# A change to a kernel

A Trainium2 kernel in raw Bass. Each change is traced through the code before it is run; then its result is given, and at the end why.

## The inputs

From the reference program:

~~~python
D_MODEL = 2048
BATCH = 1
SEQ = 256
DEPTH = 1
DEC_BATCH = 8
DEC_SEQ = 4
PAST_LEN = 256
PAGE_SIZE = 128
N_HEADS = 16
HEAD_DIM = 64
D_ATTN = N_HEADS * HEAD_DIM
D_CONV = 1024
CONV_W = 3
D_FF = ((8 * D_MODEL // 3 + 255) // 256) * 256
Q_BLOCK = 128
RMS_EPS = 1e-6
ATTN_SCALE = HEAD_DIM ** -0.5
FORGET_BIAS_INIT = 4.0
IN_SIZES = (D_ATTN, D_ATTN, D_ATTN, N_HEADS, D_CONV, D_CONV, D_CONV, D_MODEL, D_MODEL)
N_IN = sum(IN_SIZES)
kernel_name = "fox_shortconv_gated_hybrid_step"
_drawn_inputs = setup_inputs
def setup_inputs(seed: int = 0) -> dict:
    key = jax.random.key(seed)
    ks = jax.random.split(key, 24)
    n_pages = PAST_LEN // PAGE_SIZE
    n_pool = (DEC_BATCH * n_pages * 5) // 4
    nrm = lambda k, shape, s=1.0: jax.random.normal(k, shape, jnp.float32) * s
    page_table = jax.random.permutation(ks[0], n_pool)[:DEC_BATCH * n_pages]
    page_table = page_table.reshape(DEC_BATCH, n_pages).astype(jnp.int32)
    return {
        "x_prompt": nrm(ks[1], (BATCH, SEQ, D_MODEL)),
        "x_sample": nrm(ks[2], (DEC_BATCH, DEC_SEQ, D_MODEL)),
        "cache_k": nrm(ks[3], (DEPTH, n_pool, PAGE_SIZE, N_HEADS, HEAD_DIM)),
        "cache_v": nrm(ks[4], (DEPTH, n_pool, PAGE_SIZE, N_HEADS, HEAD_DIM)),
        "cache_logf": jax.nn.log_sigmoid(FORGET_BIAS_INIT + nrm(ks[5], (DEPTH, n_pool, PAGE_SIZE, N_HEADS), 0.5)),
        "state_conv": nrm(ks[6], (DEPTH, DEC_BATCH, CONV_W - 1, D_CONV)),
        "page_table": page_table,
        "c_prompt": nrm(ks[7], (BATCH, D_MODEL)),
        "c_sample": nrm(ks[8], (DEC_BATCH, D_MODEL)),
        "w_ada": nrm(ks[9], (DEPTH, D_MODEL, 6 * D_MODEL), 0.5 * D_MODEL ** -0.5),
        "b_ada": nrm(ks[10], (DEPTH, 6 * D_MODEL), 0.02),
        "g_pre1": 1.0 + nrm(ks[11], (DEPTH, D_MODEL), 0.02),
        "w_in": nrm(ks[12], (DEPTH, D_MODEL, N_IN), D_MODEL ** -0.5),
        "b_f": FORGET_BIAS_INIT + nrm(ks[13], (DEPTH, N_HEADS), 0.5),
        "w_conv": nrm(ks[14], (DEPTH, CONV_W, D_CONV), CONV_W ** -0.5),
        "w_oa": nrm(ks[15], (DEPTH, D_ATTN, D_MODEL), D_ATTN ** -0.5),
        "w_ob": nrm(ks[16], (DEPTH, D_CONV, D_MODEL), D_CONV ** -0.5),
        "w_o": nrm(ks[17], (DEPTH, D_MODEL, D_MODEL), D_MODEL ** -0.5),
        "g_post1": 1.0 + nrm(ks[18], (DEPTH, D_MODEL), 0.02),
        "g_pre2": 1.0 + nrm(ks[19], (DEPTH, D_MODEL), 0.02),
        "w_ffn_in": nrm(ks[20], (DEPTH, D_MODEL, 2 * D_FF), D_MODEL ** -0.5),
        "w_ffn_out": nrm(ks[21], (DEPTH, D_FF, D_MODEL), D_FF ** -0.5),
        "g_post2": 1.0 + nrm(ks[22], (DEPTH, D_MODEL), 0.02),
    }
def setup_inputs(seed=0):
    import zlib
    import numpy as np
    out = dict(_drawn_inputs(seed))
    spreads = {}
    factors = {'cache_logf': 8.0, 'g_post1': 8.0, 'g_pre2': 23.221, 'g_post2': 33.091}
    for name, (base, spread) in spreads.items():
        noise = np.random.default_rng([zlib.crc32(name.encode()), seed]).standard_normal(out[name].shape)
        drawn = base * np.exp(spread * noise) if base else spread * noise
        out[name] = __import__('jax').numpy.asarray(drawn.astype(out[name].dtype))
    for name, factor in factors.items():
        out[name] = (out[name] * factor).astype(out[name].dtype)
    return out
~~~

## The kernel

This version passes the check below. Parts that the changes do not touch are left out, as marked.

~~~python
from contextlib import ExitStack, contextmanager
import numpy as np
import concourse.bass as bass
import concourse.mybir as mybir
from concourse.alu_op_type import AluOpType as ALU
F32 = mybir.dt.float32
F32R = mybir.dt.float32r
I32 = mybir.dt.int32
ACT = mybir.ActivationFunctionType
AX = mybir.AxisListType
P = 128
EPS = 1e-6
MASKED = -1e30
RAW = 4
SPLIT = 2
SK = 4
SN = 512
MT = SN // P
class Own:
    def __init__(self, eng, sem):
        self.eng, self.sem, self.n, self.turn = eng, sem, 0, 0
    def mark(self, ins):
        ins.then_inc(self.sem, 1)
        self.n += 1
    def step(self):
        self.eng.sem_inc(self.sem, 1)
        self.n += 1
    def wait(self, n=None):
        self.eng.wait_ge(self.sem, (self.n if n is None else n) + self.turn)
# ... lines 30 to 38 left out
def layer(nc, x_prompt, x_sample, cache_k, cache_v, cache_logf, state_conv, page_table, c_prompt,
# ... lines 40 to 42 left out
    _, TP, D = x_prompt.shape
    SB, ST, _ = x_sample.shape
    TS = SB * ST
    NT = TP + TS
    _, POOL, PAGE, H, DH = cache_k.shape
    NPG = page_table.shape[1]
    DA = H * DH
    DC = w_conv.shape[2]
    CW = w_conv.shape[1]
# ... lines 52 to 54 left out
    KC = DC // P
# ... lines 56 to 59 left out
    PAST = NPG * PAGE
# ... lines 61 to 63 left out
    CF = 3 * DA
    CU = CF + H
    CB, CC = CU + DC, CU + 2 * DC
    CGA = CU + 3 * DC
    CGB = CGA + D
    HALVES = DC // SN
    PER_HALF = 3 * KT // SK
    HALF = SK // 2
    X_DVE = 10
    EARLY = 4
    N_UCB = 0
    N_QKV = N_UCB + EARLY + HALVES * PER_HALF
    N_MIX = N_QKV + HALVES * PER_HALF
    MIXES = D // SN
    PER_MIX = 2 * (KT // SK) + 2 * (KA // SK)
    N_O = N_MIX + MIXES * PER_MIX
    PER_O = KT // SK
    N_F1 = N_O + MIXES * PER_O
    F1S = DFF // SN
# ... lines 83 to 94 stand in the diff
    G_F2 = G_F1 + 2 * F1S
    G_END = G_F2 + MIXES
    BT = KT - MT
    R_PAGES = N_MIX // RAW
    PAGE_TURNS = SB // 2
    R_MIX = R_PAGES + NPG * PAGE_TURNS
    R_O = R_MIX + MIXES * PER_MIX // RAW
    R_F1 = R_O + MIXES * PER_O // RAW
    R_F2 = R_F1 + F1S * PER_F1 // RAW
    SPARE = 2
    ADA_G = NMOD * D // SN + SPARE
    ADA_FIRST = 2 * D // SN + SPARE
    ADA_AT = (0, 2, 5, 7, 10, 12, 15, 17)
    QKV = HALVES * PER_HALF
    A_B1 = ADA_FIRST
# ... lines 110 to 116 left out
    PIECE = 2
# ... lines 118 to 132 left out
    with ctx:
        def sem(name):
            return ctx.enter_context(nc.semaphore(name))
        base = -(-nc.sbuf_base // 64) * 64
        at = [base]
        def place(name, shape, dt=F32, where=None):
            size = 4 * int(np.prod(shape[1:]))
            if where is None:
                where = at[0]
                at[0] += -(-size // 32) * 32
            assert where % 32 == 0, name
            return nc.alloc_sbuf_tensor_at(name, shape, dt, offset=where)
# ... lines 145 to 173 left out
        a_hi = place("a_hi", [P, KT, NT], F32R)
        a_lo = place("a_lo", [P, KT, NT], F32R)
        R = at[0]
# ... lines 177 to 179 left out
        ada = [place(f"ada{s}", [P, SK, SN], where=R + s * SK * SN * 4) for s in range(RAW)]
        o_qkv = R + RAW * SK * SN * 4
# ... lines 182 to 184 left out
        yT = place("yT", [P, KC, NT], where=o_qkv + 3 * B_ACT8)
# ... lines 186 to 192 left out
        assert D * 4 + 1024 + DC * 4 + 3 * P * 4 + KT * NC * 4 <= KT * NT * 4
# ... lines 194 to 196 left out
        xn = [place(f"xn{j}", [P, SK, NT], where=o_qkv + j * SK * NT * 4) for j in range(2)]
        o = o_qkv
        z_p = place("z_p", [P, KC, CW - 1 + TP], where=o); o += KC * (CW - 1 + TP) * 4
        z_s = place("z_s", [P, KC, SB, CW - 1 + ST], where=o); o += KC * SB * (CW - 1 + ST) * 4
        u_t = place("u_t", [P, MT, NT], where=o); o += MT * NT * 4
        conv = place("conv", [P, MT, NT], where=o); o += MT * NT * 4
        acc_C = place("acc_C", [P, MT, NT], where=o - MT * NT * 4)
# ... lines 204 to 211 stand in the diff
        wf = place("wf", [P, KT, H], where=o); o += KT * H * 4
        assert o <= o_qkv + 3 * B_ACT8
        z_end = place("z_end", [P, KC, 2 + 2 * SB], where=tail)
        z_rows = place("z_rows", [2 + 2 * SB, DC], where=tail + 576)
        assert tail + 576 + DC * 4 <= top
        o_hi = place("o_hi", [P, KA, NT], F32R, where=R)
# ... lines 218 to 220 left out
        after = place("after", [P, P], where=R + 3 * DA * 4 + TP * 4)
        suf = [place(f"suf{j}", [P, SB * NPG // 2, CT, 2, 4 * ST], where=x)
               for j, x in ((0, R + 3 * DA * 4 + (TP + P) * 4), (1, tail))]
        assert 3 * DA * 4 + (TP + P) * 4 + SB * NPG * P * 2 <= 2 * B_ACT8 and tail + SB * NPG * P * 2 <= top
# ... lines 225 to 264 left out
        bank = [ctx.enter_context(nc.psum_tensor(f"bank{b}", [P, 512], F32)) for b in range(8)]
        s_c, s_rows, s_bf, s_x, s_wf, s_table, s_lfc = (sem(n) for n in (
            "c_in", "rows_in", "bf_in", "x_in", "wf_in", "table_in", "lfc_in"))
        raw_full = [sem(f"raw_full{s}") for s in range(RAW)]
        ada_full = [sem(f"ada_full{s}") for s in range(RAW)]
        ada_right = [sem(f"ada_right{s}") for s in range(RAW)]
        ada_t_full = [sem(f"ada_t_full{s}") for s in range(RAW)]
        s_out, s_kout = sem("out_done"), sem("kout_done")
        raw_turn, mm_turn, ada_turn, bank_turn = (sem(n) for n in (
            "raw_turn", "mm_turn", "ada_turn", "bank_turn"))
        hi_done = sem("hi_done")
        act_hi, act_lo = sem("act_hi"), sem("act_lo")
        consts, c_sigm, c_silu, cT_ps, cT_ready = (sem(n) for n in (
            "consts", "c_sigm", "c_silu", "cT_ps", "cT_ready"))
        rows_ps, vec_ready, x_ps = sem("rows_ps"), sem("vec_ready"), sem("x_ps")
        ada_copied, ada_T, ada_mods = (sem(n) for n in ("ada_copied", "ada_T", "ada_mods"))
        sq_done, sqr_done, ms_ps, ms_done, root_done, x1_done, x1A_done, f_done = (sem(n) for n in (
            "sq_done", "sqr_done", "ms_ps", "ms_done", "root_done", "x1_done", "x1A_done", "f_done"))
        rstd_ready, eps_done = sem("rstd_ready"), sem("eps_done")
        sumsq_done, diag_done, diag_ps = sem("sumsq_done"), sem("diag_done"), sem("diag_ps")
        x_upd, x_early, early_lo, x_act = sem("x_upd"), sem("x_early"), sem("early_lo"), sem("x_act")
        gate_done, m_done = sem("gate_done"), sem("m_done")
        f_ps, f_z, f_ln, f_lf, lfr_ps, lfr_done, cum_ps, cum_done = (sem(n) for n in (
            "f_ps", "f_z", "f_ln", "f_lf", "lfr_ps", "lfr_done", "cum_ps", "cum_done"))
# ... lines 289 to 295 stand in the diff
            sem(n) for n in ("S_ps", "S_max", "S_exp", "S_norm", "PT_ps", "PT_out", "O_ps", "O_hi", "O_lo"))
        sK_ps, sK_a, sK_d, sK_new, sQ, sS_ps, sS_max, sS_exp, sS_norm, sP_ps, sP_out, sO_sb, sOT, sO_hi, sO_lo = (
            sem(n) for n in ("sK_ps", "sK_a", "sK_d", "sK_new", "sQ", "sS_ps", "sS_max", "sS_exp", "sS_norm",
                             "sP_ps", "sP_out", "sO_sb", "sOT", "sO_hi", "sO_lo"))
        page_used = sem("page_used")
        y_ps, y_out, y_out_d, s_yout = sem("y_ps"), sem("y_out"), sem("y_out_d"), sem("yout_done")
        own_act, own_dve, own_pool, own_sp = sem("own_act"), sem("own_dve"), sem("own_pool"), sem("own_sp")
        def slots(w):
            return w[0].rearrange("(q a p) n -> q p a n", a=SK, p=P)
        wv_ada, wv_in, wv_oa, wv_ob, wv_o, wv_f1, wv_f2 = map(
            slots, (w_ada, w_in, w_oa, w_ob, w_o, w_ffn_in, w_ffn_out))
        def early_cols(v):
            return slice(v % 2 * (SN // 2), (v % 2 + 1) * (SN // 2))
        def x_copied(kt):
# ... lines 310 to 316 stand in the diff
            return (n - EARLY) % CUT, SK * ((n - EARLY) // CUT), SK
        def row_tile(n):
            name, half, b = ROWS[n]
            at_ = slice(512 * half, 512 * half + 512)
            if name == "k":
                return k_rows[0:min(P, NT - b * P), b, at_]
            return v_rows[half][:, b, :] if b < 2 else v_new[:, at_]
        def copy_row(eng, copy, n):
            dst = row_tile(n)
            eng.wait_ge(rowT_ps, n + 1)
            copy(dst, bank[ROW_BANK[n]][0:dst.shape[0], :]).then_inc((rowT_a, rowT_d)[n % 2], 1)
# ... lines 328 to 335 left out
        def _(sp):
            def load_ada(m, s, src, ring=ada):
                sp.wait_ge(ada_turn, m + 1)
                sp.dma_start(ring[s][:, :, :], src).then_inc(ada_full[s], 16)
            def load_w(n, s, src):
                sp.wait_ge(raw_turn, n + 1)
                sp.dma_start(raw[s][:, :, :], src).then_inc(raw_full[s], 16)
            def load_first(v):
                if v < 2 * SPARE:
                    col = (1 - v % 2) * D + v // 2 * (SN // 2)
                    for q in range(SK):
                        if v >= SPARE:
                            sp.wait_ge(ada_turn, SK * (v - 1) + q + 1)
                        sp.dma_start(ada[q][:, :, early_cols(v)],
                                     wv_ada[q, :, :, col:col + SN // 2]).then_inc((ada_full, ada_right)[v % 2][q], 16)
# ... lines 351 to 354 left out
            def load_rounds(n0, n1):
                for n in range(n0, n1):
                    c, k0, kn = round_of(n)
                    cols = slice(round_cols[c], round_cols[c] + SN)
                    if kn == SK:
                        load_w(N_UCB + n, n % RAW, wv_in[k0 // SK, :, :, cols])
                    else:
                        sp.wait_ge(raw_turn, N_UCB + n + 1)
                        sp.dma_start(raw[n % RAW][:, 0:kn, :],
                                     wv_early[k0 // kn, :, :, cols]).then_inc(raw_full[n % RAW], 16)
            for b in range(2):
                sp.dma_start(x_rows[:, b, :], x_prompt[0, b * P:b * P + P, :]).then_inc(s_x, 16)
            sp.dma_start(x_rows[0:TS, 2, :], x_sample.rearrange("s t n -> (s t) n")).then_inc(s_x, 16)
            load_first(0)
            load_rounds(0, 1)
            load_first(1)
# ... lines 371 to 394 stand in the diff
                if u - 1 in ADA_AT:
                    ga = A_QKV + ADA_AT.index(u - 1)
                    for q in range(SK):
                        load_ada(SK * ga + q, q, wv_ada[q, :, :, (ga - SPARE) * SN:(ga - SPARE + 1) * SN])
            sp.wait_ge(s_table, 16)
            def load_mix(i, t):
# ... lines 401 to 404 left out
                if t < 4:
                    src = wv_in[t, :, :, bass.ds(CGA + i * SN, SN)]
# ... lines 407 to 412 left out
                if t in (4, 10):
                    sp.wait_ge(raw_turn, N_MIX + PER_MIX * i + t + 1)
                    sp.sem_inc(own_sp, 1)
# ... lines 416 to 452 left out
            with sp.Fori(0, O_ADA) as i:
                load_o(i)
                sp.wait_ge(mm_turn, MT * (SPLIT + N_O))
# ... lines 456 to 459 left out
            def load_t(q):
                sp.dma_start(ada_t[q][:, :, :],
                             wv_ada[q, :, :, (ADA_T + 1 - SPARE) * SN:(ADA_T + 2 - SPARE) * SN]).then_inc(ada_t_full[q], 16)
# ... lines 463 to 477 left out
            sp.wait_ge(mm_turn, MT * (SPLIT + N_F1))
# ... lines 479 to 494 left out
        def _(pe):
            def product(n, first, last, G, kt0, hi, lo, buf, between=None, inside=None, tiles=SK):
                pe.wait_ge(raw_turn, RAW + n + 1)
                for mt in range(MT):
                    if mt == 2 and between is not None:
                        ada_transpose(between)
                    if inside is not None:
                        inside(mt)
                    if first:
                        pe.wait_ge(bank_turn, BT + MT * G + mt + 1)
                    cols = slice(mt * P, mt * P + P)
                    for a in range(tiles):
                        acc, kt = bank[mt][:, 0:NT], kt0 + a
                        pe.matmul(acc, w_hi[buf][:, a, cols], lo[:, kt, :], start=first and a == 0, stop=False)
                        pe.matmul(acc, w_hi[buf][:, a, cols], hi[:, kt, :], start=False, stop=False)
                        mm = pe.matmul(acc, w_lo[buf][:, a, cols], hi[:, kt, :], start=False,
                                       stop=last and a == tiles - 1)
                    mm.then_inc(mm_turn, 1)
# ... lines 513 to 519 left out
            def ada_transpose(g, tiles=MT):
                pe.wait_ge(ada_copied, g + 2)
                pe.wait_ge(ada_mods, g + 1)
                for m in range(tiles):
                    mm = pe.transpose(bank[5][:, m * P:m * P + P], ada_sb[:, m * P:m * P + P], ident[:, :])
                mm.then_inc(ada_T, 1)
            pe.sem_inc(mm_turn, MT * SPLIT)
            pe.sem_inc(ada_turn, RAW)
            pe.sem_inc(ada_T, 1)
# ... lines 529 to 555 left out
            def ada_group(g, ring=ada, late=0):
                pe.wait_ge(ada_copied, g + 1)
                for q in range(SK):
                    ada_slot(q, g + 1 - SPARE - late, ring)
            def round_product(n, between=None, inside=None):
                c, k0, kn = round_of(n)
                if n < EARLY:
                    pe.wait_ge(early_lo, 1)
                else:
                    pe.wait_ge(act_lo, k0 // SK + 1)
                product(N_UCB + n, True, True, G_UCB + n, k0, a_hi, a_lo, n % SPLIT, between, inside, kn)
# ... lines 567 to 594 left out
            round_product(0)
            round_product(1)
# ... lines 597 to 599 left out
            def fourth_visit(mt):
                if mt == 2:
                    ada_transpose(2, HALF)
                    pe.wait_ge(ada_copied, 4)
                    for q in range(SK):
                        early_slot(q, 3)
                if mt == 3:
# ... lines 607 to 616 stand in the diff
            keep_warm(4)
            for c in (1, 2):
                n = EARLY + CUT * c
                v = 2 * c + 4
                round_product(n)
                round_product(n + 1)
                ada_group(v)
# ... lines 624 to 643 stand in the diff
                    for a in range(SK):
                        mm = pe.matmul(bank[6][32 * a:32 * a + H, 0:NT], wf[:, k0 + a, :],
                                       part[:, k0 + a, :].bitcast(F32), start=k0 == 0 and part is a_lo,
                                       stop=k0 == KT - SK and part is a_hi, tile_position=(0, 32 * a))
            mm.then_inc(f_ps, 1)
            def turn_z():
                pe.wait_ge(z_ready, 1)
                pe.wait_ge(f_z, 1)
                for kt in range(KC):
                    mm = pe.transpose(bank[6 + kt // 4][0:2 + 2 * SB, (kt % 4) * P:(kt % 4) * P + P],
                                      z_end[:, kt, :], ident[:, :])
# ... lines 655 to 713 left out
            def first_rows(mt):
# ... lines 715 to 720 left out
                if mt == 3:
                    pe.wait_ge(bank_turn, BT + MT * (G_QKV + 4))
                    turn_rows(6)
                    turn_rows(7)
            for u in range(QKV):
# ... lines 726 to 736 left out
                if u == 19:
# ... lines 738 to 740 left out
                    pe.wait_ge(bank_turn, BT + MT * (G_QKV + 3))
# ... lines 742 to 745 left out
                if u == 21:
                    pe.wait_ge(sufT_done, 1)
                    pe.wait_ge(bank_turn, BT + MT * (G_QKV + 6))
# ... lines 749 to 828 left out
            def turn_o(s):
# ... lines 830 to 837 left out
                pe.transpose(bank[6][:, 2 * P - 2 * ST:3 * P - 2 * ST], o_s[:, P:2 * P], ident[:, :]).then_inc(sOT, 1)
            pe.wait_ge(bank_turn, BT + MT * G_MIX + 2)
# ... lines 840 to 844 left out
            pe.wait_ge(bank_turn, BT + MT * (G_MIX + 1))
# ... lines 846 to 967 left out
        def _(act):
            own = Own(act, own_act)
            act.sem_inc(ada_copied, 1)
            def split_hi(n, s, use, buf):
                act.wait_ge(raw_full[s], 16 * use)
                act.wait_ge(mm_turn, MT * n + MT)
                nc.scalar.copy(w_hi[buf][:, :, :], raw[s][:, :, :]).then_inc(hi_done, 1)
            def groups_done(n, mt):
                act.wait_ge(mm_turn, MT * SPLIT + MT * n + mt + 1)
# ... lines 977 to 991 left out
            def copy_ada(g, cols=SN):
                act.wait_ge(ada_turn, RAW + SK * g + SK)
                act.wait_ge(ada_T, g + 1)
                nc.scalar.copy(ada_sb[:, 0:cols], bank[4][:, 0:cols]).then_inc(ada_copied, 1)
            def split_act(src, kt, dst, kd, tiles=SK):
                nc.scalar.copy(dst[:, kd:kd + tiles, :], src[:, bass.ds(kt, tiles), :]).then_inc(act_hi, 1)
# ... lines 998 to 1026 left out
            def split_round(n):
                if n >= 2 * EARLY:
                    split_hi(N_UCB + n, n % RAW, n // RAW + 1, n % SPLIT)
                    return
                act.wait_ge(raw_full[n % RAW], 16 * (n // RAW + 1))
                act.wait_ge(mm_turn, MT * (N_UCB + n) + MT)
                nc.scalar.copy(w_hi[n % SPLIT][:, 0:HALF, :], raw[n % RAW][:, 0:HALF, :]).then_inc(hi_done, 1)
            def first_round(n, m0=0, m1=MT):
                if n == 2 * EARLY:
                    act.wait_ge(bank_turn, BT + MT * (G_UCB + n + 1))
                for mt in range(m0, m1):
                    groups_done(N_UCB + n, mt)
                    nc.scalar.copy(acc_half[round_of(n)[0]][:, mt, :], bank[mt][:, 0:NT]).then_inc(bank_turn, 1)
            first_root()
            def copy_x(kt):
                act.wait_ge(x_ps, kt + 1)
                nc.scalar.copy(xT[:, kt, :], bank[kt % 4][:, 0:NT]).then_inc(x_act, 1)
# ... lines 1044 to 1047 left out
            copy_ada(1, SN // 2)
# ... lines 1049 to 1051 left out
            split_round(1)
            first_round(0)
            split_round(2)
            first_round(1)
            split_round(3)
            copy_ada(2, SN // 2)
            first_round(2, 0, 2)
            copy_ada(3, SN // 2)
            first_round(2, 2)
# ... lines 1061 to 1074 stand in the diff
                split_round(n + 3)
                copy_ada(2 * c + 4)
                split_round(n + 4)
                split_round(n + 5)
# ... lines 1079 to 1096 stand in the diff
            nc.scalar.activation(lfe[:, :], lfe[:, :], ACT.Ln, bias=1.0).then_inc(f_ln, 1)
            act.wait_ge(z_ready, 1)
            def evict(u, mt):
                n, t = N_QKV + u, u % PER_HALF
                dst = (qT, kT, vT)[t // 4][:, 4 * (u // PER_HALF) + mt, :]
                groups_done(n, mt)
                if t // 4 == 0:
                    nc.scalar.mul(dst, bank[mt][:, 0:NT], SCALE).then_inc(bank_turn, 1)
                else:
                    nc.scalar.copy(dst, bank[mt][:, 0:NT]).then_inc(bank_turn, 1)
# ... lines 1107 to 1114 left out
            def new_keys(j):
                nc.scalar.copy(KTs[j][:, :, PAST:KEYS], kT[:, :, TP:NT]).then_inc(sK_new, 1)
            for u in range(QKV):
# ... lines 1118 to 1124 left out
                if u == 21:
                    act.wait_ge(sufT_ps, 1)
                    act.wait_ge(fixed, 1)
                    for b in range(4):
                        ins = nc.scalar.copy(bias_s[:, 2 * b:2 * b + 2, 0:PAST],
                                             bank[4 + b][:, :].rearrange("p (s n) -> p s n", s=2))
                    ins.then_inc(sufT_done, 1)
# ... lines 1132 to 1144 left out
                elif u % 4 == 3:
                    if u == 3:
                        act.wait_ge(y_made, 1)
# ... lines 1148 to 1158 left out
            def copy_pT(s, j):
# ... lines 1160 to 1162 left out
                nc.scalar.copy(pT_p[j][:, :], bank[(2, 7)[j]][:, 0:3 * P]).then_inc(PT_out, 1)
# ... lines 1164 to 1167 left out
            def copy_pT_s(s):
# ... lines 1169 to 1174 left out
                nc.scalar.copy(pT_s[0:TS, PAST:PAST + P], bank[4][0:TS, PAST:PAST + P]).then_inc(sP_out, 1)
            def copy_o_s(s):
# ... lines 1177 to 1181 left out
                nc.scalar.copy(o_s[:, :], bank[5][:, 0:2 * P]).then_inc(sO_sb, 1)
            def pair_hi(s):
# ... lines 1184 to 1186 left out
                nc.scalar.copy(o_hi[:, s, 0:TP], bank[3][:, 0:TP]).then_inc(O_hi, 1)
            def sample_hi(s):
# ... lines 1189 to 1191 left out
                for e in range(2):
                    rows, src = sample_out(e)
                    ins = nc.scalar.copy(sample_cols(o_hi, rows, s), src)
                ins.then_inc(sO_hi, 1)
# ... lines 1196 to 1208 left out
            for s in range(1, SB):
                copy_pT_s(s - 1)
                exp_head(s, 1)
                if s == SB - 1:
                    nc.scalar.copy(w_hi[0][:, HALF:SK, :], raw[0][:, HALF:SK, :]).then_inc(hi_done, 1)
# ... lines 1214 to 1231 left out
            def split_m(c):
                act.wait_ge(mm_turn, MT * (SPLIT + N_O - PER_MIX // 2 + c + 1))
                act.wait_ge(m_done, c + 2)
                split_act(m_T, SK * c, a_hi, SK * c)
            def mix_turn(i, last, first=False):
                for t in range(PER_MIX):
# ... lines 1238 to 1246 left out
                    if t in (3, 9):
                        if t == 9:
                            act.wait_ge(m_done, i + 1)
                        for mt in range(MT):
                            groups_done(n, mt)
                            nc.scalar.activation((gate_a if t == 3 else gate_b)[:, mt, :], bank[mt][:, 0:NT],
                                                 ACT.Sigmoid).then_inc(bank_turn, 1)
# ... lines 1254 to 1260 left out
            def gated(dst, n, i, done):
                for mt in range(MT):
# ... lines 1263 to 1269 left out
                    nc.scalar.copy(dst[:, kt, TP:NT].rearrange("p a n -> p (a n)"),
                                   bank[mt][:, TP:NT]).then_inc(bank_turn, 1)
# ... lines 1272 to 1293 left out
            def scale_x1(p):
                for kt in range(PIECE * p, PIECE * p + PIECE):
                    ins = nc.scalar.activation(x1A[:, kt, 0:TP], xT[:, kt, 0:TP], ACT.Identity,
                                               scale=modA[:, kt, 0:1])
                ins.then_inc(x1A_done, 1)
            def split_h2(p):
# ... lines 1300 to 1304 left out
                nc.scalar.copy(a_hi[:, k0:k0 + PIECE, TP:NT], x1A[:, k0:k0 + PIECE, TP:NT]).then_inc(act_hi, 1)
# ... lines 1306 to 1317 left out
            def f1_turn(i, ga=None, first=False, last=False):
                for t in range(PER_F1):
# ... lines 1320 to 1326 left out
                    if t == 3:
                        act.wait_ge(bank_turn, BT + MT * (G_F1 + 2 * i + 1))
# ... lines 1329 to 1339 left out
            def split_f1(t):
                act.wait_ge(mm_turn, MT * (SPLIT + N_F2 + t - RAW + 1))
                if t < 2:
                    act.wait_ge(bank_turn, BT + MT * (G_F1 + 2 * (t + 1) + 1))
# ... lines 1344 to 1360 left out
            for c in range(4):
                for b in range(3):
                    rows = min(P, NT - b * P)
                    if (c, b) != (3, 1):
                        act.wait_ge(y_ps, n + 1)
                        nc.scalar.copy(y_rows[0:rows, b, SN * c:SN * c + SN], bank[n % 4][0:rows, :]).then_inc(y_out, 1)
                    n += 1
        @block.vector
        def _(dve):
            own = Own(dve, own_dve)
            tt, ts, stt = nc.vector.tensor_tensor, nc.vector.tensor_scalar, nc.vector.scalar_tensor_tensor
# ... lines 1372 to 1375 left out
            def groups_done(n, mt):
                dve.wait_ge(mm_turn, MT * SPLIT + MT * n + mt + 1)
# ... lines 1378 to 1381 left out
            dve.sem_inc(raw_turn, RAW)
            dve.sem_inc(m_done, 1)
            dve.sem_inc(sqr_done, MT)
            dve.sem_inc(ada_mods, 1)
# ... lines 1386 to 1389 left out
            tt(cT[:, :, 0:NC], bank[6][:, 0:KT * NC].rearrange("p (k r) -> p k r", k=KT), c_sig[:, :, :],
               ALU.mult).then_inc(cT_ready, 1)
# ... lines 1392 to 1398 left out
            def copy_x(kt):
                dve.wait_ge(x_ps, kt + 1)
                nc.vector.tensor_copy(xT[:, kt, :], bank[kt % 4][:, 0:NT]).then_inc(bank_turn, 1)
            def refine_root(n):
# ... lines 1403 to 1408 left out
                stt(rstd[:, :], sq4[:, 0, :], 1.5, rstd[:, :], ALU.add, ALU.mult).then_inc(rstd_ready, 1)
                dve.wait_ge(rstd_ready, n)
            def first_root():
                dve.wait_ge(sumsq_done, 4)
                ts(small[:, 0:3], small[:, 12:15], 1.0 / D, EPS, ALU.mult, ALU.add).then_inc(ms_done, 1)
# ... lines 1414 to 1422 left out
                for b in range(3):
                    ins = ts(diag[:, b, :], ident[:, :], small[:, 6 + b:7 + b], None, ALU.mult)
                ins.then_inc(diag_done, 1)
# ... lines 1426 to 1434 left out
            def add_ada(n, g):
                dve.wait_ge(ada_T, n + 2)
                g = g - SPARE
                src = bank[5][:, :].rearrange("p (m j r) -> p m r j", m=MT, j=4)[:, :, 0:NC, :]
                nc.vector.tensor_reduce(mods[:, bass.ds(MT * g, MT), :], src, AX.X, ALU.add).then_inc(ada_mods, 1)
# ... lines 1440 to 1465 left out
            def prepare_shift(visit, c, a0=0, a1=SK):
# ... lines 1467 to 1470 left out
                ins = tt(v, v, cond(mods, k0, a1 - a0), ALU.add)
                if a1 < SK:
                    ins.then_inc(x_early, 1)
                    dve.wait_ge(x_early, 1)
                else:
                    ins.then_inc(x_upd, 1)
                    dve.wait_ge(x_upd, c + 1)
            def h_lo(c, h=None):
                k0 = SK * c
                for a0 in range(0, SK, PIECE) if h is None else (PIECE * h,):
# ... lines 1481 to 1484 left out
                    ins = tt(a_lo[:, k0 + a0:k0 + a0 + PIECE, TP:NT], xn[c % 2][:, a0:a0 + PIECE, TP:NT],
                             a_hi[:, k0 + a0:k0 + a0 + PIECE, TP:NT].bitcast(F32), ALU.subtract)
                ins.then_inc(early_lo if h == 0 else act_lo, 1)
            def add_first(v):
                add_ada(v, SPARE + (v - SPARE) // 2 + SK * (1 - v % 2))
# ... lines 1490 to 1494 left out
            def split_round(n):
                if n >= 2 * EARLY:
                    split_lo(N_UCB + n, n % RAW, n % SPLIT)
                    return
                dve.wait_ge(hi_done, N_UCB + n + 1)
                tt(w_lo[n % SPLIT][:, 0:HALF, :], raw[n % RAW][:, 0:HALF, :],
# ... lines 1501 to 1507 stand in the diff
                    tt(dst[:, mt, :], bank[mt][:, 0:NT], dst[:, mt, :], ALU.add).then_inc(bank_turn, 1)
            for kt in range(X_DVE):
                copy_x(kt)
            first_root()
            copy_rows_in()
            add_early(0)
            first_rstd()
            prepare_scale(0, 0, 0, HALF)
            split_round(0)
# ... lines 1517 to 1519 left out
            dve.sem_inc(bank_turn, KT - X_DVE)
            h_lo(0, 0)
            split_round(1)
            split_round(2)
            split_round(3)
            add_early(2)
            prepare_scale(2, 0, HALF, SK)
            add_early(3)
            prepare_shift(3, 0, HALF, SK)
            h_lo(0, 1)
            for n in range(EARLY, 2 * EARLY):
                split_round(n)
                if n > EARLY:
# ... lines 1533 to 1545 stand in the diff
                split_round(n + 2)
                later_round(n + 1)
                split_round(n + 3)
                add_first(2 * c + 4)
                later_round(n + 2)
                prepare_scale(2 * c + 4, c + 1)
                split_round(n + 4)
                later_round(n + 3)
# ... lines 1554 to 1562 stand in the diff
                                           st_T[:, :, :, :]))
            def make_z(half, u, C, n):
                dve.wait_ge(bank_turn, BT + MT * (G_UCB + n + 2))
                own.wait()
                for mt in range(MT):
                    kt = MT * half + mt
                    own.mark(tt(z_p[:, kt, CW - 1:CW - 1 + TP], C[:, mt, 0:TP], u[:, mt, 0:TP], ALU.mult))
                    own.mark(tt(z_s[:, kt, :, CW - 1:CW - 1 + ST], C[:, mt, TP:NT].rearrange("p (s t) -> p s t", s=SB),
                                u[:, mt, TP:NT].rearrange("p (s t) -> p s t", s=SB), ALU.mult))
                own.wait()
            def conv_taps(kt, mt, wc):
                c_p = conv[:, mt, 0:TP]
# ... lines 1575 to 1580 left out
                own.mark(ts(c_s, zs0, wc(0), None, ALU.mult))
                for tap in (1, 2):
                    zp, zs = z_at(tap)
                    own.wait()
                    own.mark(stt(c_p, zp, wc(tap), c_p, ALU.mult, ALU.add))
                    own.mark(stt(c_s, zs, wc(tap), c_s, ALU.mult, ALU.add))
            def conv_tile(half, mt):
                kt = MT * half + mt
                conv_taps(bass.ds(kt, 1), mt, lambda tap: vecT[:, 4 * KT + tap * KC + kt:4 * KT + tap * KC + kt + 1])
            n = EARLY + 3 * CUT
            later_round(n)
            split_round(n + 2)
# ... lines 1593 to 1621 stand in the diff
            for a in range(1, SK):
                own.wait()
                own.mark(tt(lfz[:, :], bank[6][32 * a:32 * a + H, 0:NT], lfz[:, :], ALU.add))
            own.wait()
            own.mark(ts(lfe[:, :], lfz[:, :], -1.0, None, ALU.mult))
            own.wait()
            tt(lfe[:, :], lfe[:, :], lfz[:, :], ALU.min).then_inc(f_z, 1)
# ... lines 1629 to 1634 left out
            def copy_lf():
                dve.wait_ge(lfr_ps, 1)
                for b in range(3):
                    rows = min(P, NT - b * P)
                    ins = nc.vector.tensor_copy(lfr[0:rows, b, :], bank[6][0:rows, H * b:H * b + H])
                ins.then_inc(lfr_done, 1)
# ... lines 1641 to 1648 left out
            def copy_sums():
# ... lines 1650 to 1652 left out
                for j in range(2):
                    rows = suf[j][:, :, :, 0, :].rearrange("p s c (q t) -> p (s c) q t", t=ST)
                    src = bank[7][:, n * j:n * j + n].rearrange("p (s q) -> p s q", q=4)
                    ins = nc.vector.tensor_copy(rows, src.unsqueeze(3).broadcast_to([P, n // 4, 4, ST]))
                ins.then_inc(suf_done, 1)
# ... lines 1658 to 1672 left out
                dve.sem_inc(cum_done, 1)
            def copy_KT(s, n):
# ... lines 1675 to 1677 left out
                if s == 0:
                    groups_done(N_QKV + QKV - 2, MT - 1)
# ... lines 1680 to 1683 left out
                nc.vector.tensor_copy(KTs[s % 2][:, 4:8, (n // 2) * P:(n // 2) * P + P],
                                      bank[5][:, :].rearrange("p (f n) -> p f n", f=4)).then_inc(sK_d, 1)
            for u in range(QKV):
                n = N_QKV + u
                if u < QKV - 1:
                    split_lo(n + 1, (u + 1) % RAW, (u + 1) % SPLIT)
                if u < 2:
# ... lines 1691 to 1700 stand in the diff
                if u - 1 in ADA_AT:
                    ga = A_QKV + ADA_AT.index(u - 1)
                    add_ada(ga, ga)
                if u == 1:
                    copy_z()
                if u == 4:
                    copy_lf()
                    new_sums()
                if u == 19:
                    dve.wait_ge(fixed, 1)
                    ts(newk[0:H, :], cq[:, :], -1.0, None, ALU.mult).then_inc(newk_ready, 1)
# ... lines 1712 to 1722 left out
            def max_head(s, j):
# ... lines 1724 to 1735 left out
                ts(small[:, 4 * j:4 * j + 2], small[:, 4 * j:4 * j + 2], -1.0, None, ALU.mult).then_inc(S_max, 1)
            def norm_head(s, j):
# ... lines 1738 to 1741 left out
                ts(s_p[j][:, P:3 * P], s_p[j][:, P:3 * P], small[:, 4 * j + 3:4 * j + 4], None,
                   ALU.mult).then_inc(S_norm, 1)
            def max_sample(s):
# ... lines 1745 to 1752 left out
                ts(small[:, 8:9], small[:, 8:9], -1.0, None, ALU.mult).then_inc(sS_max, 1)
            def norm_sample(s):
# ... lines 1755 to 1757 left out
                ts(s_s[:, :], s_s[:, :], small[:, 9:10], None, ALU.mult).then_inc(sS_norm, 1)
            def pair_lo(s):
# ... lines 1760 to 1762 left out
                tt(o_lo[:, s, 0:TP], bank[3][:, 0:TP], o_hi[:, s, 0:TP].bitcast(F32), ALU.subtract).then_inc(O_lo, 1)
            def sample_lo(s):
# ... lines 1765 to 1767 left out
                for e in range(2):
                    rows, src = sample_out(e)
                    ins = tt(sample_cols(o_lo, rows, s), src, sample_cols(o_hi, rows, s).bitcast(F32), ALU.subtract)
                ins.then_inc(sO_lo, 1)
# ... lines 1772 to 1796 left out
            def mix_turn(i, last, first=False):
                for t in range(PER_MIX):
# ... lines 1799 to 1805 left out
                    if t == 5:
                        for mt in range(MT):
                            groups_done(n, mt)
                            tt(m_T[:, bass.ds(MT * i + mt, 1), :].rearrange("p a n -> p (a n)"), bank[mt][:, 0:NT],
                               gate_a[:, mt, :], ALU.mult).then_inc(bank_turn, 1)
# ... lines 1811 to 1813 left out
                    if t == 11:
                        for mt in range(MT):
                            groups_done(n, mt)
                            tt(gate_b[:, mt, :], bank[mt][:, 0:NT], gate_b[:, mt, :], ALU.mult).then_inc(bank_turn, 1)
                        dve.wait_ge(bank_turn, BT + MT * (G_MIX + 4 * i + 3 + 2))
                        m = m_T[:, bass.ds(MT * i, MT), :]
                        tt(m, m, gate_b[:, :, :], ALU.add).then_inc(m_done, 1)
# ... lines 1821 to 1824 left out
            def add_square(mt, squares, sums):
                dve.wait_ge(sq_done, squares)
                dve.wait_ge(sqr_done, sums)
                tt(sqr[:, :], sqr[:, :], sq4[:, mt, :], ALU.add).then_inc(sqr_done, 1)
# ... lines 1829 to 1845 left out
            for t in range(PER_O):
                split_lo(N_O + PER_O * i + t + 1, (t + 1) % RAW, (t + 1) % SPLIT)
                if t == 1:
# ... lines 1849 to 1851 left out
                    dve.wait_ge(bank_turn, BT + MT * (G_O + i + 1))
# ... lines 1853 to 1858 left out
            def add_normed(src, done, before_last):
# ... lines 1860 to 1869 left out
                for p in range(PIECES):
                    more = times(p + 1) if p + 1 < PIECES else None
                    own.wait(scaled_to)
                    tt(piece(xT, p), piece(xT, p), piece(src, p), ALU.add).then_inc(done, 1)
                    scaled_to = more
            def h2_lo(p):
# ... lines 1876 to 1880 left out
                ins = tt(a_lo[:, k0:k0 + PIECE, TP:NT], x1A[:, k0:k0 + PIECE, TP:NT],
                         a_hi[:, k0:k0 + PIECE, TP:NT].bitcast(F32), ALU.subtract)
                if p % 2:
                    ins.then_inc(act_lo, 1)
            def last_r():
                dve.wait_ge(bank_turn, BT + MT * (G_F1 + 1))
# ... lines 1887 to 1895 left out
            def h2_times_rstd(p):
# ... lines 1897 to 1902 left out
                tt(v, v, mods[:, 3 * KT + k0:3 * KT + k0 + PIECE, 1:NC].unsqueeze(3).broadcast_to(
                    [P, PIECE, SB, ST]), ALU.add).then_inc(f_done, 1)
# ... lines 1905 to 1909 left out
            def f1_turn(i, first=False, last=False, ga=None):
                for t in range(PER_F1):
# ... lines 1912 to 1925 left out
                    if t == 3:
                        for mt in range(MT):
                            dve.wait_ge(gate_done, MT * i + mt + 1)
                            tt(sg[:, mt, :], bank[mt][:, 0:NT], sg[:, mt, :], ALU.mult).then_inc(bank_turn, 1)
# ... lines 1930 to 1932 left out
                    if t == 7:
                        for mt in range(MT):
                            groups_done(n, mt)
                            tt(hid[:, bass.ds(MT * i + mt, 1), :].rearrange("p a n -> p (a n)"),
                               bank[mt][:, 0:NT], sg[:, mt, :], ALU.mult).then_inc(bank_turn, 1)
# ... lines 1938 to 1966 left out
        def _(pool):
# ... lines 1968 to 2027 left out
            def samples_q(s):
                if s > 0:
                    pool.wait_ge(sS_ps, s)
                for e in range(2):
                    rows = slice(DH * e, DH * e + DH)
                    dst = q_bd[rows, :, :].rearrange("p c (r x) -> p c r x", r=2)[:, :, :, ST * e:ST * e + ST]
                    ins = g.tensor_copy(dst, sample_cols(qT, rows, s))
# ... lines 2035 to 2056 left out
def kernel(**inputs):
# ... lines 2058 to 2066 left out
    SB, ST, _ = arrays["in_x_sample"].shape
    L, _, _, H, DH = arrays["in_cache_k"].shape
    _, _, CP, DC = arrays["in_state_conv"].shape
# ... lines 2070 to 2076 left out
~~~

## The check

Each version is built for the chip and then run in the instruction-level simulator with its race detector on. The run must end, and the outputs must be finite and agree with the reference within bounds. A version can fail by a data race, a semaphore race, a deadlock, NaN or inf, wrong values, a read of memory that it has not written, or a refusal by the build. The simulator fills memory that was never written with NaN and refuses most reads of bytes that still belong to an earlier tile.

## Change 1, to the kernel above

~~~diff
--- before.py
+++ after.py
@@ -83,12 +83,11 @@
     PER_F1 = 2 * KT // SK
     N_F2 = N_F1 + F1S * PER_F1
     PER_F2 = 2 * (KF // SK)
-    CUT = 5
+    CUT = 6
     ROUNDS = EARLY + CUT * (KT // SK)
-    N_B1 = N_UCB + ROUNDS
+    assert N_UCB + ROUNDS == N_QKV
     G_UCB = 0
-    G_B1 = G_UCB + ROUNDS
-    G_QKV = G_B1 + 1
+    G_QKV = G_UCB + ROUNDS
     G_MIX = G_QKV + 3 * HALVES
     G_O = G_MIX + 4 * MIXES
     G_F1 = G_O + MIXES
@@ -204,8 +203,8 @@
         acc_B = place("acc_B", [P, MT, NT], where=tail)
         acc_u1 = place("acc_u1", [P, MT, NT], where=o_qkv + 3 * B_ACT8)
         acc_C1 = place("acc_C1", [P, MT, NT], where=o_qkv + 3 * B_ACT8 + MT * NT * 4)
-        acc_half = (u_t, acc_C, acc_B, acc_u1, acc_C1)
-        o = o_qkv + 20480
+        acc_B1 = place("acc_B1", [P, MT, NT], where=o); o += MT * NT * 4
+        acc_half = (u_t, acc_C, acc_B, acc_u1, acc_C1, acc_B1)
         lfz = place("lfz", [H, NT], where=o); o += NT * 4
         lfe = place("lfe", [H, NT], where=o); o += NT * 4
         st_T = place("st_T", [P, KC, SB, 2], where=o); o += KC * SB * 2 * 4
@@ -289,7 +288,7 @@
         s_zout = sem("zout_done")
         fixed, newk_ready, pool_sel, sums_ready = (sem(n) for n in ("fixed", "newk_ready", "pool_sel", "sums_ready"))
         z_ready, z_ps, z_out = sem("z_ready"), sem("z_ps"), sem("z_out")
-        z_made, y_made = sem("z_made"), sem("y_made")
+        y_made = sem("y_made")
         rowT_ps, rowT_a, rowT_d, suf_ps, suf_done, sufT_ps, sufT_done = (sem(n) for n in (
             "rowT_ps", "rowT_a", "rowT_d", "suf_ps", "suf_done", "sufT_ps", "sufT_done"))
         S_ps, S_max, S_exp, S_norm, PT_ps, PT_out, O_ps, O_hi, O_lo = (
@@ -310,7 +309,7 @@
             return (bank_turn, kt + 1) if kt < X_DVE else (x_act, kt - X_DVE + 1)
         wv_early = w_in[0, 0:SK * P, :].rearrange("(h a p) n -> h p a n", a=HALF, p=P)
         half_cols = {"q": CQ, "k": CK, "v": CV}
-        round_cols = (CU, CC, CB, CU + SN, CC + SN)
+        round_cols = (CU, CC, CB, CU + SN, CC + SN, CB + SN)
         def round_of(n):
             if n < 2 * EARLY:
                 return n % EARLY, HALF * (n // EARLY), HALF
@@ -371,24 +370,22 @@
             load_rounds(1, 4)
             load_first(2)
             load_first(3)
-            load_rounds(4, 8)
+            load_rounds(4, 10)
             load_first(4)
-            load_rounds(8, 10)
+            load_rounds(10, 11)
             load_first(5)
-            load_rounds(10, 11)
+            load_rounds(11, 12)
             load_first(6)
-            load_rounds(11, 14)
+            load_rounds(12, 14)
             load_first(7)
-            load_rounds(14, 16)
+            load_rounds(14, 18)
             load_first(8)
-            load_rounds(16, 19)
+            load_rounds(18, 20)
             load_first(9)
-            load_rounds(19, ROUNDS)
-            for t in range(SK):
-                load_w(N_B1 + t, t % RAW, wv_in[t, :, :, CB + SN:CB + 2 * SN])
-                if t == 2:
-                    for q in range(SK):
-                        load_ada(SK * A_B1 + q, q, wv_ada[q, :, :, (A_B1 - SPARE) * SN:(A_B1 - SPARE + 1) * SN])
+            load_rounds(20, 24)
+            for q in range(SK):
+                load_ada(SK * A_B1 + q, q, wv_ada[q, :, :, (A_B1 - SPARE) * SN:(A_B1 - SPARE + 1) * SN])
+            load_rounds(24, ROUNDS)
             for u in range(QKV):
                 col = half_cols["qkv"[u % PER_HALF // 4]] + u // PER_HALF * SN
                 load_w(N_QKV + u, u % RAW, wv_in[u % 4, :, :, col:col + SN])
@@ -607,10 +604,10 @@
                     ada_transpose(3, HALF)
             round_product(2, None, fourth_visit)
             round_product(3)
-            for n in range(EARLY, 2 * EARLY):
+            for n in range(EARLY, 2 * EARLY + 1):
                 round_product(n)
             ada_group(4)
-            round_product(2 * EARLY, 4)
+            round_product(2 * EARLY + 1, 4)
             ada_group(5)
             keep_warm(1)
             ada_transpose(5)
@@ -624,20 +621,20 @@
                 round_product(n + 2, v)
                 round_product(n + 3)
                 ada_group(v + 1)
-                def shift_transposes(mt):
-                    if mt == 1:
-                        ada_transpose(v + 1)
-                round_product(n + 4, None, shift_transposes)
-            for n in range(EARLY + 3 * CUT, ROUNDS):
+                round_product(n + 4, v + 1)
+                round_product(n + 5)
+            n = EARLY + 3 * CUT
+            round_product(n)
+            round_product(n + 1)
+            ada_group(A_B1)
+            round_product(n + 2, A_B1)
+            for n in range(EARLY + 3 * CUT + 3, ROUNDS):
                 round_product(n)
             def ada_beside(g, t, ring, late=0):
                 if t == 1:
                     ada_group(g, ring, late)
                 if t == 3:
                     ada_transpose(g)
-            for t in range(SK):
-                product(N_B1 + t, t == 0, t == 3, G_B1, SK * t, a_hi, a_lo, t % SPLIT)
-                ada_beside(A_B1, t, ada)
             pe.wait_ge(s_wf, 16)
             for k0 in range(0, KT, SK):
                 for part in (a_lo, a_hi):
@@ -1061,14 +1058,15 @@
             split_h(0, 1)
             split_round(4)
             first_round(3)
-            for n in range(5, 2 * EARLY + 1):
+            for n in range(5, 2 * EARLY + 2):
                 split_round(n)
+            first_round(2 * EARLY)
+            split_round(2 * EARLY + 2)
             copy_ada(4)
-            split_round(2 * EARLY + 1)
-            first_round(2 * EARLY)
+            first_round(2 * EARLY + 1)
             copy_ada(5)
             split_h(1)
-            split_round(2 * EARLY + 2)
+            split_round(2 * EARLY + 3)
             for c in (1, 2):
                 n = EARLY + CUT * c
                 split_round(n + 2)
@@ -1079,18 +1077,14 @@
                 copy_ada(2 * c + 5)
                 split_h(c + 1)
                 split_round(n + 6)
+                split_round(n + 7)
             act.dma_start(wf[:, :, :], w_in[0, :, CF:CF + H].rearrange("(k p) n -> p k n", p=P)).then_inc(s_wf, 16)
-            for n in range(EARLY + 3 * CUT + 2, ROUNDS):
+            n = EARLY + 3 * CUT
+            split_round(n + 2)
+            split_round(n + 3)
+            copy_ada(A_B1)
+            for n in range(EARLY + 3 * CUT + 4, ROUNDS + 1):
                 split_round(n)
-            for t in range(SK):
-                split_round(ROUNDS + t)
-                if t == 3:
-                    copy_ada(A_B1)
-            split_round(ROUNDS + SK)
-            act.wait_ge(z_made, 1)
-            for mt in range(MT):
-                groups_done(N_B1 + SK - 1, mt)
-                nc.scalar.copy(yT[:, MT + mt, :], bank[mt][:, 0:NT]).then_inc(bank_turn, 1)
             act.wait_ge(f_z, 1)
             own.mark(nc.scalar.activation(lfe[:, :], lfe[:, :], ACT.Exp))
             own.wait()
@@ -1501,7 +1495,7 @@
                    w_hi[n % SPLIT][:, 0:HALF, :].bitcast(F32), ALU.subtract).then_inc(raw_turn, 1)
             def later_round(n):
                 dst = acc_half[round_of(n)[0]]
-                if n in (EARLY, 2 * EARLY + 1):
+                if n in (EARLY, 2 * EARLY + 2):
                     dve.wait_ge(bank_turn, BT + MT * (G_UCB + n + 1))
                 for mt in range(MT):
                     groups_done(N_UCB + n, mt)
@@ -1533,13 +1527,14 @@
                     later_round(n - 1)
             split_round(2 * EARLY)
             later_round(2 * EARLY - 1)
+            split_round(2 * EARLY + 1)
+            split_round(2 * EARLY + 2)
             add_first(4)
             prepare_scale(4, 1)
-            split_round(2 * EARLY + 1)
             add_first(5)
             prepare_shift(5, 1)
             h_lo(1)
-            split_round(2 * EARLY + 2)
+            split_round(2 * EARLY + 3)
             for c in (1, 2):
                 n = EARLY + CUT * c
                 later_round(n)
@@ -1554,9 +1549,11 @@
                 split_round(n + 5)
                 add_first(2 * c + 5)
                 prepare_shift(2 * c + 5, c + 1)
+                later_round(n + 4)
                 h_lo(c + 1)
-                later_round(n + 4)
                 split_round(n + 6)
+                later_round(n + 5)
+                split_round(n + 7)
             dve.wait_ge(act_lo, 4)
             own.mark(nc.vector.memset(z_p[:, :, 0:CW - 1], 0.0))
             own.mark(nc.vector.tensor_copy(z_s[:, :, :, 0:CW - 1],
@@ -1593,29 +1590,26 @@
             later_round(n + 1)
             split_round(n + 3)
             make_z(0, u_t, acc_C, n + 1)
+            add_ada(A_B1, A_B1)
             later_round(n + 2)
             split_round(n + 4)
+            conv_tile(0, 0)
+            conv_tile(0, 1)
             later_round(n + 3)
             split_round(n + 5)
+            conv_tile(0, 2)
+            conv_tile(0, 3)
             later_round(n + 4)
             make_z(1, acc_u1, acc_C1, n + 4)
-            dve.sem_inc(z_made, 1)
+            later_round(n + 5)
             split_round(n + 6)
-            conv_tile(0, 0)
-            conv_tile(0, 1)
-            split_round(n + 7)
-            conv_tile(0, 2)
-            conv_tile(0, 3)
+            own.mark(nc.vector.tensor_copy(z_end[:, :, 0:2], z_p[:, :, TP:TP + 2]))
+            nc.vector.tensor_copy(z_end[:, :, 2:2 + 2 * SB].rearrange("p k (s t) -> p k s t", s=SB),
+                                  z_s[:, :, :, ST:ST + 2]).then_inc(z_ready, 1)
             own.wait()
-            split_round(n + 8)
             for mt in range(MT):
                 own.mark(tt(yT[:, mt, :], acc_B[:, mt, :], conv[:, mt, :], ALU.mult))
             own.wait()
-            split_round(n + 9)
-            own.mark(nc.vector.tensor_copy(z_end[:, :, 0:2], z_p[:, :, TP:TP + 2]))
-            nc.vector.tensor_copy(z_end[:, :, 2:2 + 2 * SB].rearrange("p k (s t) -> p k s t", s=SB),
-                                  z_s[:, :, :, ST:ST + 2]).then_inc(z_ready, 1)
-            add_ada(A_B1, A_B1)
             dve.wait_ge(s_bf, 16)
             dve.wait_ge(f_ps, 1)
             own.mark(ts(lfz[:, :], bank[6][0:H, 0:NT], bf[:, 0:1], None, ALU.add))
@@ -1691,10 +1685,9 @@
                     conv_tile(1, 2 * u)
                     conv_tile(1, 2 * u + 1)
                 if u == 2:
-                    dve.wait_ge(bank_turn, BT + MT * (G_B1 + 2))
                     own.wait()
                     for mt in range(MT):
-                        ins = tt(yT[:, MT + mt, :], yT[:, MT + mt, :], conv[:, mt, :], ALU.mult)
+                        ins = tt(yT[:, MT + mt, :], acc_B1[:, mt, :], conv[:, mt, :], ALU.mult)
                         if mt < MT - 1:
                             own.mark(ins)
                     ins.then_inc(y_made, 1)
~~~

### Trace

1. Hunks in order.
   - Constants: `CUT = 6`, `N_B1`/`G_B1` removed, `G_QKV = G_UCB + ROUNDS`.
   - Layout: `acc_B1` placed at `o`; `lfz`, `lfe`, `st_T`, `wf` follow it; `acc_half` gains a sixth entry.
   - `z_made` removed; `round_cols` gains `CB + SN`.
   - SP: load order regrouped, B1 loads become rounds.
   - PE: rounds 8 and 9 in the first pass, the ada transpose moves into `round_product(n + 4, v + 1)`, A_B1 moves into the last pass, the B1 product loop goes.
   - ACT: splits and `first_round` regrouped; the copy of B1 into `yT` goes.
   - DVE: handoff constant 2*EARLY+2, splits reordered, `conv_tile(0, ..)` moved up, `z_end` copies moved before the `yT` product, `add_ada(A_B1)` moved up, the `yT` second half reads `acc_B1`, and a `bank_turn` wait is removed.

2. Counts. KT=16, SK=4, MT=4, NT=288, KC=8. N_QKV = 0+4+2*12 = 28. ROUNDS = 4+6*4 = 28, so the assert holds. `round_of`: n=4..7 gives cuts 0..3 at tiles 2..3; n=8 gives (4,0,4), n=9 gives (5,0,4), n=10 gives (0,4,4), n=27 gives (5,12,4). Each cut covers all 16 tiles.

3. Is every round loaded, split and evicted exactly once?
   - SP loads 0, 1-3, 4-9, 10, 11, 12-13, 14-17, 18-19, 20-23, 24-27.
   - ACT splits 5..9, 10, 11, then 12..17, 18..23, then 24, 25, 26..28.
   - DVE splits 8, 9, 10, 11, then 12..17, 18..23, then 24..28. Split 28 is QKV u=0, and the QKV loop begins at 29.
   - Evictions: ACT 0-3, DVE 4-7, ACT 8-9, DVE 10-27. Each range is complete.

4. Can two engines' `bank_turn` increments mix? After the x copies the value is 16. ACT `first_round(8)` waits 12+4*9 = 48 = 16+32, which is rounds 0..7. DVE `later_round(10)` waits 12+44 = 56, rounds 0..9. At the end, PE's QKV u=0 waits 12+112+mt+1, which is round 27's eviction, before ACT evicts at u=3. The increments are ordered.

5. Deadlock in the first pass. ACT's split 10 needs mm_turn 44, round 8 finished. Round 9 on PE reaches mt 2 and waits for `ada_copied` 6. ACT reaches `copy_ada(4)` after split 10, and that needs only `ada_group(4)`, issued before round 9. DVE's splits 9 and 10 come before `add_first(4)` and need only hi 10. No cycle.

6. Middle trip c=1, n=10. Round 14 waits at mt 2 for `copy_ada(7)`. ACT gets there after split 15, which needs round 13. `add_first(7)` on DVE waits for that transpose, while round 14's banks need `later_round(13)`, already issued. Round 15 needs split 15, also before. It drains.

7. Last pass, n=22. `ada_group(10)` follows round 23, and the transpose sits in round 24. DVE has issued splits 24 and 25 and `later_round(23)` before `add_ada(10)` waits for `ada_T` 12. ACT copies after split 25, which needs round 23. This advances too.

8. Layout bytes from o_qkv: z_p 8*258*4 = 8256, z_s 1536, ending at 9792; u_t 4608 to 14400; conv 4608 to 19008. `acc_B1` is 19008..23616, lfz to 24768, lfe to 25920, st_T 512 to 26432, wf 1024 to 27456. The limit, taking B_ACT8 as 8*288*4 = 9216, is 27648. It fits, and 19008 is a multiple of 32. What else early code keeps at 19008..23616 lies in left-out placements and is undecided.

9. `acc_C` is conv's own storage (`where=o - MT * NT * 4`). Does the earlier `conv_tile(0, 0)` destroy it? `make_z(0, u_t, acc_C, n + 1)` reads it first and ends in `own.wait()`; later rounds address cuts 2..5. That order protects it. `acc_u1` and `acc_C1` lie under `yT`; `make_z(1, ..)` reads both with a closing `own.wait()` before `yT` is written.

10. Does the `acc_B1` read at u=2 lose its cover with the removed wait? Its last write is `later_round(27)`. At u=2 DVE has passed `split_lo(31)`, paired with hi_done 32 (the helper body is left out; the printed early split waits `hi_done` n+1). ACT's split 31 waits mm_turn 128, round 29 done, and round 28 on PE had waited for all four round 27 evictions. The chain orders write before read.

11. Now the moved `z_end` copies. The layout says `acc_B = place("acc_B", [P, MT, NT], where=tail)` and `z_end = place("z_end", [P, KC, 2 + 2 * SB], where=tail)`. No printed line between them changes `tail`, and that stretch is wholly printed. `z_end` is 8*18*4 = 576 bytes, exactly `acc_B[:, 0, 0:144]`.

12. Previously `yT` was formed from `acc_B`, then `own.wait()`, then `z_end` was written. Now the order is: marked copy to `z_end[:, :, 0:2]`; a second copy to `z_end[:, :, 2:...]` ending in `.then_inc(z_ready, 1)`; `own.wait()`; `tt(yT[:, mt, :], acc_B[:, mt, :], conv[:, mt, :], ALU.mult)`. The mt=0 product reads bytes both copies write.

13. Is the second copy at least ordered with that read? It raises `z_ready`, not `own_dve`, so `own.wait()` covers only the marked first copy, and DVE does not wait on `z_ready` there. The Trainium skill's VectorE page states that the drain does not make a same-engine read after write safe without a semaphore, and that the tail of the preceding output can be read stale. The second copy immediately precedes the mt=0 product, apart from a sequencer wait. The overlap is therefore an unordered write and read of SBUF.

14. Apart from timing, the values are wrong: 144 columns of B in tile 0 are replaced by conv-state tails (finite), so `yT` tile 0 is spoiled for prompt tokens 0..143. Conv itself is covered by the own waits, and the rest of `acc_B` by `make_z(1)`'s `bank_turn` wait.

15. Ranking. The unordered overlap between the `z_ready` copy and the `acc_B` read is present on every schedule and is met during the run, before any output comparison. Wrong values would follow if the detector accepted same-engine order; the kernel's own marks between dependent DVE instructions suggest it does not. The forecast is a data race at `tail`, with wrong values as the alternative.

Verdict before the run: it fails with a data race (chance of passing: 3 in 100).

### Result

The version read memory that it had not written, or went out of bounds.

~~~text
RuntimeError: Attempt to read data for sbuf tensor acc_B_107 (id: 64) accessed memory that's potentially conflicting with
  - z_end_115 (line 143, 
~~~

## Trying a fix

Steps 11 to 14 found this fault. `acc_B_107` is the operand of the first `yT` product, and `z_end_115` is the later tensor sharing offset `tail`. The simulator's ownership check reported it before a race; the message stops after line 143.

~~~diff
--- before.py
+++ after.py
@@ -1604,11 +1604,11 @@
             later_round(n + 5)
             split_round(n + 6)
-            own.mark(nc.vector.tensor_copy(z_end[:, :, 0:2], z_p[:, :, TP:TP + 2]))
-            nc.vector.tensor_copy(z_end[:, :, 2:2 + 2 * SB].rearrange("p k (s t) -> p k s t", s=SB),
-                                  z_s[:, :, :, ST:ST + 2]).then_inc(z_ready, 1)
             own.wait()
             for mt in range(MT):
                 own.mark(tt(yT[:, mt, :], acc_B[:, mt, :], conv[:, mt, :], ALU.mult))
             own.wait()
+            own.mark(nc.vector.tensor_copy(z_end[:, :, 0:2], z_p[:, :, TP:TP + 2]))
+            nc.vector.tensor_copy(z_end[:, :, 2:2 + 2 * SB].rearrange("p k (s t) -> p k s t", s=SB),
+                                  z_s[:, :, :, ST:ST + 2]).then_inc(z_ready, 1)
             dve.wait_ge(s_bf, 16)
             dve.wait_ge(f_ps, 1)
~~~

All four reads of `acc_B` now finish, under `own.wait()`, before `z_end` takes its bytes, as in the passing kernel. No count changes, and `z_ready` still comes before the wait for `f_ps`, so no cycle appears. The remaining risk is a fault after this point, chiefly the late `acc_B1` read at u=2 or a left-out user of its bytes. Its write is ordered through PE and ACT, so a pass is likely. Chance of passing: 84 in 100.

The patched version passed the check.

The run confirms that the moved copies were the fault and that no second one lay behind it in the check; the patched version was not run on a chip. The patch cures the fault and gives up one part of the change: `z_ready` again follows the `yT` products. The forecast's ordering of the `acc_B1` write through PE and ACT rests partly on the left-out body of `split_lo`.

## Why change 1 failed

The deciding rule is the check's own: most reads of bytes that hold another tile's data are refused, this one included, however well the accesses are ordered. Before the change the four `yT` products and an `own.wait()` came first, so the older tensor was dead when its bytes were reused.

A chip would be harmed (not run). It has no notion of which tensor owns bytes, and by the code the first copy is complete before the product, so B columns of tile 0 would already be overwritten by values from `z_p`. Waits alone could not have saved the values.

The trace in hindsight. Steps 11, 12 and 14 reached the true place. Step 13 then asked only whether the copy was "at least ordered with that read", and step 15 forecast a race at `tail`. It assumed that a lacking wait was the first thing to be reported.

The lacking wait on the second copy is real, because its increment goes to `z_ready`. But step 12 itself lists the first copy as marked, with `own.wait()` ahead of the product. That copy is fully ordered before the product and still lies in `acc_B`'s bytes, so the read is of another tensor's data on every schedule. The check as printed has a rule about bytes that belong to another tile, and step 15 weighed only a race and wrong values and left that rule out.

The patched version has neither fault: both copies follow the products and the `own.wait()`. On recount these hold: the 28 rounds of step 2, the `bank_turn` waits of 48 and 56 in step 4, and, with step 8's value for `B_ACT8`, 27456 bytes against 27648.

To carry over. When a change moves a write ahead of a read, compare the `where=` placements of the two tensors. If the bytes written and the bytes read overlap and the read comes second, the old data is gone even with every wait in place, and this checker refuses most such reads as a read of another tensor's bytes.
